# Two-layer block: bidirectional gated recurrence, depthwise convolution, MLPs and modulated norms

A Trainium2 kernel in Tile, and a series of changes to it. Each change is traced through the code, then its result is given.

Activations stay in SBUF with features on partitions and 640 tokens along the free dimension, handled as two column halves. Every large matmul is a sum of three F32R products of high and low parts; `fetch` loads weights in the order of `plan` and splits them, and `linear` runs units and hands each PSUM result to an evacuation function. Layer 0 runs eight heads whose scan stages are interleaved with the projections of the next head, or after the last head with the first gate units, through `scan_slot`; layer 1 runs the gated convolution on DVE from the list `bg`, which `between` and `drain` work off. Modulation vectors come from PE matmuls for layer 0 and from DVE multiply-and-sum calls for layer 1. Tile derives the waits for data from the recorded reads and writes, and a tile takes its slot at its first write.

## The inputs

The reference program's inputs, by name, type and shape:

~~~text
x_prompt: float32 [1, 128, 1024]
x_sample: float32 [1, 512, 1024]
c: float32 [1, 1024]
state_hgrn: float32 [1, 1, 2, 8, 128, 128]
c_ctx: float32 [1024]
w_mod: float32 [2, 1024, 6144]
b_mod: float32 [2, 6144]
norm_mix: float32 [2, 1024]
norm_mlp: float32 [2, 1024]
hgrn_w_in: float32 [1, 1024, 5120]
hgrn_lb_fwd: float32 [1, 1024]
hgrn_lb_bwd: float32 [1, 1024]
hgrn_g_norm: float32 [1, 1024]
hgrn_w_out: float32 [1, 1024, 1024]
conv_w_pw1: float32 [1, 1024, 2048]
conv_w_dw: float32 [1, 31, 1024]
conv_b_dw: float32 [1, 1024]
conv_ln_g: float32 [1, 1024]
conv_ln_b: float32 [1, 1024]
conv_w_pw2: float32 [1, 1024, 1024]
mlp_w1: float32 [2, 1024, 4096]
mlp_w2: float32 [2, 4096, 1024]
final_norm: float32 [1024]
~~~

## The kernel

This version passes the check below.

~~~python
from contextlib import ExitStack
import numpy as np
import concourse.bass as bass
import concourse.tile as tile
from concourse import mybir
from concourse._compat import with_exitstack
F32 = mybir.dt.float32
F32R = mybir.dt.float32r
U8 = mybir.dt.uint8
AF = mybir.ActivationFunctionType
ALU = mybir.AluOpType
PSUM = bass.MemoryType.PSUM
P = 128
D = 1024
KT = D // P
NCTX = 128
NLAT = 512
NT = NCTX + NLAT
HALF = NT // 2
NTILE = NT // P
HEADS = 8
GRID_W = 64
CONV_K = 31
PAD = CONV_K // 2
EPS = 1e-6
K_MAX = float(np.float32(1.0 - 1e-6))
UW = 3 * PAD + NT
YW = NT + PAD
LEVELS = (1, 2, 4, 8, 16, 32, 64)
VEC = {}
_n = 0
for _name, _w in (("c", 16), ("b_mod", 96), ("norm_mix", 16), ("norm_mlp", 16), ("lb", 16), ("g_norm", 8),
                  ("b_dw", 8), ("ln_g", 8), ("ln_b", 8), ("final_norm", 8), ("w_dw", 8 * CONV_K)):
    VEC[_name] = slice(_n, _n + _w)
    _n += _w
NVEC = _n
HW = 336
CUT = 304
CA = 5
CB = 6
COLS = (((0, HALF), (HALF, NT)), ((0, CUT), (CUT, NT)))
def segs(lo, hi):
    r = []
    if lo < NCTX:
        r.append((0, lo, min(hi, NCTX)))
    if hi > NCTX:
        r.append((1, max(lo, NCTX), hi))
    return r
def ap(t, off, dims):
    b = t[:]
    return bass.AP(tensor=b.tensor, offset=b.offset + off, ap=[list(b.ap[0])] + [list(d) for d in dims])
@with_exitstack
def hybrid_step(ctx: ExitStack, tc: tile.TileContext, xt, vec, pos, masks, ident_in, state, c_rows, w_mod0, w_mod1,
                w_in, w_out, w_pw1, w_pw2, w_mlp, y, new_state):
    nc = tc.nc
    act, dve, pe, pool, sync = nc.scalar, nc.vector, nc.tensor, nc.gpsimd, nc.sync
    const = ctx.enter_context(tc.tile_pool(name="const", bufs=1))
    raw = ctx.enter_context(tc.tile_pool(name="raw", bufs=3))
    wpool = ctx.enter_context(tc.tile_pool(name="wpool", bufs=5))
    hpool = ctx.enter_context(tc.tile_pool(name="hpool", bufs=KT))
    mmp = ctx.enter_context(tc.tile_pool(name="mmp", bufs=3, space=PSUM))
    scp = ctx.enter_context(tc.tile_pool(name="scp", bufs=3, space=PSUM))
    axp = ctx.enter_context(tc.tile_pool(name="axp", bufs=2, space=PSUM))
    vt = const.tile([P, NVEC], F32, name="vt")
    pe_t = const.tile([P, 4, 8 + GRID_W], F32, name="pe_t")
    sync.dma_start(pe_t[:], pos)
    ident = const.tile([P, P], F32, name="ident")
    mask = const.tile([P, len(LEVELS) - 1, P // 2], U8, name="mask")
    ones = const.tile([P, P], F32, name="ones")
    pool.memset(ones[:], 1.0)
    eps = const.tile([P, 2], F32, name="eps")
    pool.memset(eps[:, 0:1], EPS)
    pool.memset(eps[:, 1:2], EPS * P)
    def v(name):
        return vt[:, VEC[name]]
    cs = const.tile([P, KT, 32], F32, name="cs")
    pool.memset(cs[:], 0.0)
    csg = const.tile([P, 16], F32, name="csg")
    mod = const.tile([P, 2, 48, 2], F32, name="mod")
    amod = const.tile([P, 2, 2, KT, 2], F32, name="amod")
    def mod_done(layer, j, src):
        bm = ap(vt, VEC["b_mod"].start + layer * 48 + j * 16, [[4, 4], [1, 4], [0, 2]])
        dst = ap(mod, (layer * 48 + j * 16) * 2, [[8, 4], [2, 4], [1, 2]])
        dve.tensor_tensor(dst, src, bm, ALU.add)
        for which in range(2):
            if j != (0, 2)[which]:
                continue
            base = (layer * 48 + (8, 32)[which]) * 2
            nw = VEC[("norm_mix", "norm_mlp")[which]].start + layer * 8
            dve.scalar_tensor_tensor(
                amod[:, layer, which].rearrange("p k s -> p (k s)"), ap(mod, base, [[1, 16]]), 1.0,
                ap(vt, nw, [[1, 8], [0, 2]]), ALU.add, ALU.mult)
    def mod_steps(wmp, j):
        box = {}
        def step(k, hf):
            if k == 0 and hf == 0:
                box["ps"] = axp.tile([P, 512], F32, tag="ax", name="ps_mod")
            ps = box["ps"]
            wm = wmp.tile([P, D], F32, tag="wm", name="wm")
            c0 = j * 2 * D + hf * D
            sync.dma_start(wm[:], w_mod0[k * P:(k + 1) * P, c0:c0 + D])
            for q in range(2):
                g = hf * 2 + q
                pe.matmul(ps[32 * g:32 * g + 32, :], cs[:, k, :], wm[:, q * 512:(q + 1) * 512],
                          start=k == 0, stop=k == KT - 1)
        def finish():
            row = wmp.tile([P, 512], F32, tag="mrow", name="mrow", bufs=1)
            act.copy(row[:], box["ps"][:])
            pt = axp.tile([P, 512], F32, tag="ax", name="pt_mod")
            for b in range(4):
                pe.transpose(pt[:, b * P:(b + 1) * P], row[:, b * P:(b + 1) * P], ident[:])
            mod_done(0, j, ap(pt, 0, [[32, 4], [P, 4], [1, 2]]))
        return [lambda k=k, hf=hf: step(k, hf) for k in range(KT) for hf in range(2)] + [finish]
    def mod_steps_dve(wmp):
        cb = wmp.tile([P, 2, D], F32, name="cb")
        cbs = wmp.tile([P, 2, D], F32, name="cbs")
        raw_m = wmp.tile([P, 48, 2], F32, name="raw_m")
        sync.dma_start(cb[:], c_rows.partition_broadcast(P))
        act.activation(cbs[:], cb[:], AF.Sigmoid)
        pool.tensor_tensor(cbs[:], cbs[:], cb[:], ALU.mult)
        box = {}
        def step(i, s):
            if s == 0:
                box["w"] = wmp.tile([P, D], F32, tag="wm", name="wm1", bufs=3)
                sync.dma_start(box["w"][:], w_mod1[i])
            tc.keep_in_program_order(dve.scalar_tensor_tensor(
                cb[:, s], box["w"][:], 1.0, cbs[:, s], ALU.mult, ALU.mult, accum_out=raw_m[:, i, s:s + 1]))
            if s == 1 and i % 16 == 15:
                mod_done(1, i // 16, ap(raw_m, (i - 15) * 2, [[8, 4], [2, 4], [1, 2]]))
        return [lambda i=i, q=q: step(i, q) for i in range(48) for q in range(2)]
    def mvec(layer, chunk, m, s):
        return mod[:, layer, chunk * 8 + m, s:s + 1]
    MLP = [[[w_mlp[l, c, u] for u in range(16)] for c in range(4)] for l in range(2)]
    PW1 = [w_pw1[u] for u in range(16)]
    PW2 = [w_pw2[u] for u in range(8)]
    plan = [w_in[u] for u in range(40)] + [w_out[u] for u in range(8)]
    plan += MLP[0][0]
    both_n = len(plan)
    plan += MLP[0][1] + MLP[0][2] + MLP[0][3]
    busy = len(plan)
    plan += MLP[0][1][:CA] + PW1 + MLP[0][1][CA:] + MLP[0][2] + MLP[0][3] + PW2 + PW1
    plan += MLP[1][0] + MLP[1][1] + MLP[1][2] + PW2
    calm = len(plan)
    plan += MLP[1][3][:CB] + MLP[1][0] + MLP[1][1] + MLP[1][2] + MLP[1][3][:CB] + MLP[1][3][CB:]
    split_w = []
    pos_w = [0]
    def fetch(upto):
        while len(split_w) < min(upto, len(plan)):
            i = len(split_w)
            rw = raw.tile([P, KT, P], F32, tag="rw", name="rw")
            sync.dma_start(rw[:], plan[i])
            wh = wpool.tile([P, KT, P], F32R, tag="wh", name="wh")
            wl = wpool.tile([P, KT, P], F32R, tag="wl", name="wl")
            act.copy(wh[:], rw[:])
            eng = pool if i < 2 or busy <= i < calm or (both_n <= i < busy and i % 2) else dve
            eng.tensor_tensor(wl[:], rw[:], wh[:].bitcast(F32), ALU.subtract)
            split_w.append((wh, wl))
    def split(src, hi, lo, eng=dve):
        act.copy(hi, src)
        eng.tensor_tensor(lo, src, hi.bitcast(F32), ALU.subtract)
    def new_act(tag):
        return [(hpool.tile([P, HW], F32R, tag=tag + "h", name=tag + "h"),
                 hpool.tile([P, HW], F32R, tag=tag + "l", name=tag + "l")) for _ in range(KT)]
    def unit_k(ps, w, acts, k, n):
        wh, wl = w
        hi, lo = acts[k]
        pe.matmul(ps[:, :n], wh[:, k, :], hi[:, :n], start=k == 0, stop=False)
        pe.matmul(ps[:, :n], wl[:, k, :], hi[:, :n], start=False, stop=False)
        pe.matmul(ps[:, :n], wh[:, k, :], lo[:, :n], start=False, stop=k == KT - 1)
    def half_unit(w, acts, n):
        ps = mmp.tile([P, 512], F32, tag="mm", name="ps_mm")
        for k in range(KT):
            unit_k(ps, w, acts, k, n)
        return ps[:, :n]
    bg = []
    budget = [0.0, 2.4]
    def between():
        budget[0] += budget[1]
        while bg and budget[0] > 0:
            c, f = bg.pop(0)
            budget[0] -= c
            f()
        if not bg:
            budget[0] = 0.0
    def drain(mark=None):
        while bg:
            if mark is not None and mark not in bg:
                break
            bg.pop(0)[1]()
    def linear(n, acts, evac, cols, group=8, after=between, u0=0, done=None):
        first = pos_w[0]
        pos_w[0] += n
        for g0 in range(0, n, group):
            us = range(g0, min(g0 + group, n))
            for half in cols:
                lo, hi = cols[half]
                for u in us:
                    fetch(first + u + 3)
                    evac(u0 + u, half, lo, hi, half_unit(split_w[first + u], acts[half], hi - lo))
                    after()
                if done and g0 + group >= n:
                    done(half)
    def inv_rms(tp, acc, n, scale, col):
        ps = axp.tile([P, 512], F32, tag="ax", name="ps_n")
        pe.matmul(ps[:, :n], ones[:], acc, start=True, stop=True)
        rs = tp.tile([P, HW], F32, tag="rs", name="rs", bufs=2)
        act.activation(rs[:, :n], ps[:, :n], AF.Sqrt, bias=eps[:, col:col + 1], scale=scale)
        dve.reciprocal(rs[:, :n], rs[:, :n])
        return rs
    def rms_stat(tp, xs, n):
        box = {}
        def sq(k):
            if k == 0:
                box["acc"] = tp.tile([P, HW], F32, tag="nacc", name="nacc", bufs=2)
                act.activation(box["acc"][:, :n], xs(0), AF.Square)
            else:
                t = tp.tile([P, HW], F32, tag="nsq", name="nsq", bufs=2)
                act.activation(t[:, :n], xs(k), AF.Square)
                dve.tensor_tensor(box["acc"][:, :n], box["acc"][:, :n], t[:, :n], ALU.add)
        def fin():
            box["rs"] = inv_rms(tp, box["acc"][:, :n], n, 1.0 / D, 0)[:, :n]
        return box, [(0.45, lambda k=k: sq(k)) for k in range(KT)] + [(2.0, fin)]
    def modulate(t, layer, which, k, lo, hi, eng=dve):
        for s, a, b in segs(lo, hi):
            eng.tensor_scalar(t[:, a - lo:b - lo], t[:, a - lo:b - lo], amod[:, layer, which, k, s:s + 1],
                              mvec(layer, 3 * which, k, s), ALU.mult, ALU.add)
    def norm_steps(tp, x, layer, which, acts, lo, hi):
        n = hi - lo
        box, steps = rms_stat(tp, lambda k: x[:, k, lo:hi], n)
        def apply(k):
            t = tp.tile([P, HW], F32, tag="nt", name="nt", bufs=2)
            dve.tensor_tensor(t[:, :n], x[:, k, lo:hi], box["rs"], ALU.mult)
            modulate(t, layer, which, k, lo, hi)
            split(t[:, :n], acts[k][0][:, :n], acts[k][1][:, :n])
        return steps + [(1.2, lambda k=k: apply(k)) for k in range(KT)]
    def residual(x, layer, chunk):
        def evac(u, half, lo, hi, ps):
            for s, a, b in segs(lo, hi):
                dve.scalar_tensor_tensor(x[:, u, a:b], ps[:, a - lo:b - lo], mvec(layer, chunk, u, s),
                                         x[:, u, a:b], ALU.mult, ALU.add)
        return evac
    def load_x(x, engs):
        for k in range(KT):
            sync.dma_start(x[:, k], xt[:, k])
            if k < 4:
                src = ap(pe_t, k * (8 + GRID_W), [[1, 8], [0, GRID_W]])
            else:
                src = ap(pe_t, (k - 4) * (8 + GRID_W) + 8, [[0, 8], [1, GRID_W]])
            xs = x[:, k, NCTX:].rearrange("p (r c) -> p r c", c=GRID_W)
            engs[k % len(engs)].tensor_tensor(xs, xs, src, ALU.add)
    both = {0: COLS[0][0], 1: COLS[0][1]}
    h = {0: new_act("a"), 1: new_act("b")}
    first_ps = [[(mmp, "mm"), (scp, "sc")][half][0].tile([P, 512], F32, tag=("mm", "sc")[half], name=f"ps_f{half}")
                for half in (0, 1) for _ in range(3)]
    with tc.tile_pool(name="start", bufs=1) as st:
        x0 = st.tile([P, KT, NT], F32, name="x0")
        load_x(x0, (dve, pool))
        sync.dma_start(vt[:], vec)
        sync.dma_start(ident[:], ident_in)
        act.activation(csg[:], v("c"), AF.Sigmoid)
        dve.tensor_tensor(cs[:, :, 0:2], v("c").rearrange("p (k s) -> p k s", s=2),
                          csg[:].rearrange("p (k s) -> p k s", s=2), ALU.mult)
        acc = st.tile([P, NT], F32, name="acc0")
        act.activation(acc[:], x0[:, 0], AF.Square)
        for k in range(1, KT):
            t = st.tile([P, NT], F32, tag="sq0", name="sq0", bufs=2)
            act.activation(t[:], x0[:, k], AF.Square)
            dve.tensor_tensor(acc[:], acc[:], t[:], ALU.add)
        rs = [inv_rms(st, acc[:, lo:hi], hi - lo, 1.0 / D, 0) for lo, hi in COLS[0]]
        sel4 = st.tile([P, 2], F32, name="sel4")
        dve.tensor_tensor(sel4[:], ident[:, 0:2], ident[:, 32:34], ALU.add)
        dve.tensor_tensor(sel4[:], sel4[:], ident[:, 64:66], ALU.add)
        dve.tensor_tensor(sel4[:], sel4[:], ident[:, 96:98], ALU.add)
        wv = w_mod0.rearrange("(k p) (c b f) -> c b p k f", p=P, c=6, f=256)
        def first_mods(b):
            wm = st.tile([P, 2, KT, 256], F32, tag="wmb", name="wmb", bufs=3)
            for c in range(2):
                sync.dma_start(wm[:, c], wv[c, b])
            ps = axp.tile([P, 512], F32, tag="ax", name="ps_m0")
            for k in range(KT):
                g = k % 4
                pe.matmul(ps[32 * g:32 * g + 32, :], cs[:, k, :], wm[:, :, k, :], start=k < 4, stop=k >= 4)
            row = st.tile([P, 512], F32, tag="row0", name="row0", bufs=2)
            act.copy(row[:], ps[:])
            pt = axp.tile([P, 8], F32, tag="ax", name="pt_m0")
            for i in range(4):
                pe.matmul(pt[:, 2 * i:2 * i + 2], row[:, i * P:(i + 1) * P], sel4[:], start=True, stop=True)
            m0 = 2 * b
            dve.tensor_tensor(ap(mod, m0 * 2, [[16, 2], [2, 2], [1, 2]]), ap(pt, 0, [[4, 2], [2, 2], [1, 2]]),
                              ap(vt, VEC["b_mod"].start + m0, [[8, 2], [1, 2], [0, 2]]), ALU.add)
            dve.scalar_tensor_tensor(ap(amod, m0 * 2, [[1, 4]]), ap(mod, (8 + m0) * 2, [[1, 4]]), 1.0,
                                     ap(vt, VEC["norm_mix"].start + m0, [[1, 2], [0, 2]]), ALU.add, ALU.mult)
            if b == 0:
                fetch(3)
        def first_norm(b):
            for k in (2 * b, 2 * b + 1):
                for half, (lo, hi) in enumerate(COLS[0]):
                    dve.tensor_tensor(x0[:, k, lo:hi], x0[:, k, lo:hi], rs[half][:, :HALF], ALU.mult)
            for k in (2 * b, 2 * b + 1):
                modulate(x0[:, k], 0, 0, k, 0, NT)
                for half, (lo, hi) in enumerate(COLS[0]):
                    split(x0[:, k, lo:hi], h[half][k][0][:, :HALF], h[half][k][1][:, :HALF], (dve, pool)[half])
        def first_units(b):
            for k in (2 * b, 2 * b + 1):
                for half in range(2):
                    for u in range(3):
                        unit_k(first_ps[3 * half + u], split_w[u], h[half], k, HALF)
        for b in range(5):
            if b < 4:
                first_mods(b)
                first_norm(b)
            if b:
                first_units(b - 1)
        pos_w[0] = 3
        mf = st.tile([P, len(LEVELS) - 1, P // 2], F32, name="mf")
        sync.dma_start(mf[:], masks)
        pool.tensor_copy(mask[:], mf[:])
        lbt = const.tile([P, 16], F32, name="lbt")
        lbe = const.tile([P, 16], F32, name="lbe")
        lbr = const.tile([P, 16], F32, name="lbr")
        dve.tensor_tensor(lbt[:], v("lb"), v("lb"), ALU.subtract)
        act.activation(lbe[:], lbt[:], AF.Exp)
        dve.reciprocal(lbr[:], lbe[:])
        dve.tensor_tensor(lbe[:], lbe[:], lbr[:], ALU.mult)
        dve.tensor_tensor(lbt[:], lbe[:], lbe[:], ALU.subtract)
        dve.tensor_scalar(lbt[:], lbt[:], 0.0, None, ALU.max)
        dve.tensor_scalar(lbt[:], lbt[:], -1.0, 1.0, ALU.mult, ALU.add)
    oright = ExitStack()
    op = oright.enter_context(tc.tile_pool(name="oall", bufs=1, side="right"))
    o_all = op.tile([P, HEADS, NT], F32, name="o_all")
    gp = oright.enter_context(tc.tile_pool(name="gp", bufs=1, side="right"))
    sel = gp.tile([P, 64], F32, name="sel")
    pool.memset(sel[:], 0.0)
    pool.memset(sel[:, 32:33], 1.0)
    rso = gp.tile([P, NT], F32, name="rso")
    def g_evac(u, half, lo, hi, ps):
        g = gp.tile([P, HALF], F32, tag="gs", name="gs", bufs=3)
        o = o_all[:, u, lo:hi]
        act.activation(g[:], ps, AF.Sigmoid)
        dve.tensor_tensor(g[:], ps, g[:], ALU.mult)
        dve.scalar_tensor_tensor(o, g[:], v("g_norm")[:, u:u + 1], o, ALU.mult, ALU.mult)
    def o_squares(ssq, heads):
        for half in range(2):
            for i in heads:
                sq = gp.tile([P, HALF], F32, tag="osq", name="osq", bufs=4)
                act.activation(sq[:], o_all[:, i, half * HALF:(half + 1) * HALF], AF.Square)
                g = i % 4
                pe.matmul(ssq[half][32 * g:32 * g + 32, :HALF], sel[:, 32 - i // 4:64 - i // 4], sq[:],
                          start=i < 4, stop=i >= 4)
    with tc.tile_pool(name="wm0", bufs=2) as wmp, tc.tile_pool(name="hd", bufs=1) as hd:
        KF, QB, KB, QF = 0, NT, 2 * NT, 3 * NT
        TOFF = {}
        off = 0
        for lv in LEVELS[1:] + (128,):
            TOFF[lv] = off
            off += NT // lv
        TW = off
        PARTS = ((0, 3), (3, 2))
        class Head:
            pass
        def proj_evac(hs):
            def evac(u, half, lo, hi, ps):
                if u == 0:
                    if half == 0:
                        hs.q = hd.tile([P, NT], F32, tag="q", name="q", bufs=2)
                    sg = hd.tile([P, HALF], F32, tag="sg", name="sg", bufs=2)
                    act.activation(sg[:], ps, AF.Sigmoid)
                    dve.tensor_tensor(hs.q[:, lo:hi], ps, sg[:], ALU.mult)
                elif u == 1:
                    if half == 0:
                        hs.v = hd.tile([P, NT], F32, tag="v", name="v")
                        hs.a = hd.tile([P, 4, NT], F32, tag="a", name="a", bufs=2)
                    act.copy(hs.v[:, lo:hi], ps)
                else:
                    d = u - 2
                    act.activation(hs.a[:, 2 * d, lo:hi], ps, AF.Sigmoid, scale=-1.0)
                    if half == 1:
                        dve.tensor_scalar(hs.a[:, 2 * d], hs.a[:, 2 * d], lbt[:, 8 * d + hs.i:8 * d + hs.i + 1],
                                          K_MAX, ALU.mult, ALU.min)
            return evac
        HB = P // 2
        def blocks(hs, x, y, evac, other=False):
            ps = scp.tile([P, 512], F32, tag="sc", name="ps_sc")
            for t in range(NTILE):
                for b in range(2):
                    s0 = t * P + b * HB
                    t0 = t * P + (1 - b if other else b) * HB
                    pe.matmul(ps[b * HB:(b + 1) * HB, t * HB:(t + 1) * HB], x[:, s0:s0 + HB], y[:, t0:t0 + HB],
                              start=True, stop=True)
            evac(ps[:, :NTILE * HB].rearrange("p (t c) -> p t c", c=HB))
        def decay(hs, li):
            lv = LEVELS[li]
            a = hs.a
            nb = NT // (2 * lv)
            xy = hd.tile([P, 2, NT], F32, tag="xy", name="xy", bufs=2)
            act.copy(ap(xy, 0, [[2 * lv, 2 * nb], [lv, 2], [1, lv]]),
                     ap(a, 0, [[2 * lv, 2 * nb], [2 * NT + lv, 2], [1, lv]]))
            hs.xy[li] = xy
            base, tt = (NT, hs.g) if lv == 1 else (TW, hs.tot)
            o = 0 if lv == 1 else TOFF[lv]
            fw = ap(a, KF, [[QF - KF + lv, 2], [2 * lv, nb], [1, lv]])
            dve.tensor_tensor(fw, fw, ap(tt, o + 1, [[-1, 2], [2, nb], [0, lv]]), ALU.mult)
            bw = ap(a, QB, [[KB - QB + lv, 2], [2 * lv, nb], [1, lv]])
            dve.tensor_tensor(bw, bw, ap(tt, o + base + 1, [[-1, 2], [2, nb], [0, lv]]), ALU.mult)
            dve.tensor_tensor(ap(hs.tot, TOFF[2 * lv], [[TW, 2], [1, nb]]), ap(tt, o, [[base, 2], [2, nb]]),
                              ap(tt, o + 1, [[base, 2], [2, nb]]), ALU.mult)
        def stage_start(hs):
            a = hs.a
            hs.xy = {}
            hs.g = hd.tile([P, 2, NT], F32, tag="g", name="g")
            hs.tot = hd.tile([P, 2, TW], F32, tag="tot", name="tot")
            for d, (kk, qq) in enumerate(((KF, QF), (KB, QB))):
                dve.tensor_scalar(hs.g[:, d], a[:, kk // NT], -1.0, 1.0, ALU.mult, ALU.add)
                dve.tensor_tensor(a[:, qq // NT], hs.q[:], hs.g[:, d], ALU.mult)
            ks = hd.tile([P, NT], F32, tag="ks", name="ks")
            hs.ks = ks
            dve.tensor_tensor(ks[:], a[:, KF // NT], a[:, KB // NT], ALU.add)
            hs.vt = hd.tile([P, NTILE, P], F32, tag="vt", name="vt_h")
            for t0, n in PARTS:
                ps = scp.tile([P, 512], F32, tag="sc", name="ps_vt")
                for j in range(n):
                    pe.transpose(ps[:, j * P:(j + 1) * P], hs.v[:, (t0 + j) * P:(t0 + j + 1) * P], ident[:])
                act.copy(hs.vt[:, t0:t0 + n], ps[:, :n * P].rearrange("p (t c) -> p t c", c=P))
            decay(hs, 0)
        def score(hs, li):
            if li < 0:
                hs.sc = hd.tile([P, NTILE, HB], F32, tag="scs", name="scs")
                blocks(hs, hs.ks[:], hs.q[:], lambda ps: act.copy(hs.sc[:], ps))
                return
            x, y = hs.xy[li][:, 0], hs.xy[li][:, 1]
            if li < len(LEVELS) - 1:
                blocks(hs, x, y, lambda ps: dve.copy_predicated(hs.sc[:], ap(mask, li * HB, [[0, NTILE], [1, HB]]), ps))
                return
            hs.s = hd.tile([P, NTILE, P], F32, tag="s", name="s")
            def evac(ps):
                for b in range(2):
                    r = slice(b * HB, (b + 1) * HB)
                    act.copy(hs.s[r, :, b * HB:(b + 1) * HB], hs.sc[r])
                    act.copy(hs.s[r, :, (1 - b) * HB:(2 - b) * HB], ps[r])
            blocks(hs, x, y, evac, other=True)
        def stage_level(hs, li):
            score(hs, li - 2)
            decay(hs, li)
        FW_T = (0, 1, 2, 3)
        BW_T = (0, 4, 3, 2)
        def stage_kt(hs):
            score(hs, len(LEVELS) - 2)
            hs.kt = hd.tile([P, 8, P], F32, tag="g", name="kt")
            for d, tiles in enumerate((FW_T, BW_T)):
                ps = scp.tile([P, 512], F32, tag="sc", name="ps_kt")
                for i, t in enumerate(tiles):
                    pe.transpose(ps[:, i * P:(i + 1) * P], hs.a[:, 2 * d, t * P:(t + 1) * P], ident[:])
                act.copy(hs.kt[:, 4 * d:4 * d + 4], ps[:].rearrange("p (t c) -> p t c", c=P))
        def stage_state(hs):
            score(hs, len(LEVELS) - 1)
            hs.st = hd.tile([P, 2, 3, P], F32, tag="st", name="st")
            for d, tiles in enumerate((FW_T, BW_T)):
                ps = scp.tile([P, 512], F32, tag="sc", name="ps_u")
                for i, t in enumerate(tiles):
                    pe.matmul(ps[:, i * P:(i + 1) * P], hs.kt[:, 4 * d + i], hs.vt[:, t], start=True, stop=True)
                ns = hd.tile([P, P], F32, tag="ns", name="ns", bufs=2)
                act.copy(ns[:], ps[:, :P])
                sync.dma_start(new_state[d, hs.i], ns[:])
                for i in range(1, 4):
                    dve.scalar_tensor_tensor(hs.st[:, d, i - 1], hs.si[:, d] if i == 1 else hs.st[:, d, i - 2],
                                             ap(hs.tot, d * TW + TOFF[128] + tiles[i], [[1, 1]]),
                                             ps[:, i * P:(i + 1) * P], ALU.mult, ALU.add)
        def stage_out(hs):
            for t0, n in PARTS:
                ps = scp.tile([P, 512], F32, tag="sc", name="ps_o")
                for j in range(n):
                    t = t0 + j
                    o = ps[:, j * P:(j + 1) * P]
                    pe.matmul(o, hs.vt[:, t], hs.s[:, t], start=True, stop=t == 0)
                    if t:
                        sf = hs.si[:, 0] if t == 1 else hs.st[:, 0, t - 2]
                        sb = hs.si[:, 1] if t == 4 else hs.st[:, 1, 3 - t]
                        pe.matmul(o, sf, hs.a[:, 3, t * P:(t + 1) * P], start=False, stop=False)
                        pe.matmul(o, sb, hs.a[:, 1, t * P:(t + 1) * P], start=False, stop=True)
                act.copy(o_all[:, hs.i, t0 * P:(t0 + n) * P], ps[:, :n * P])
        def stages(hs):
            return [lambda: stage_start(hs)] + [lambda i=i: stage_level(hs, i) for i in range(1, len(LEVELS))] + \
                [lambda: stage_kt(hs), lambda: stage_state(hs), lambda: stage_out(hs)]
        todo, mods = [], []
        for j in (1, 2):
            mods += mod_steps(wmp, j)
        slot = [0, 0]
        NSTAGE = len(LEVELS) + 3
        def scan_slot():
            slot[0] += 1
            while todo and slot[1] * 8 < slot[0] * NSTAGE:
                todo.pop(0)()
                slot[1] += 1
            if mods and slot[2]:
                mods.pop(0)()
        slot.append(0)
        for i in range(HEADS):
            hs = Head()
            hs.i = i
            slot[:] = [0, 0, 1 <= i < 7]
            hs.si = hd.tile([P, 2, P], F32, tag="si", name="si", bufs=2)
            sync.dma_start(hs.si[:], state[:, :, i])
            if i == 0:
                for u in range(3):
                    for half in range(2):
                        proj_evac(hs)(u, half, *both[half], first_ps[3 * half + u][:, :HALF])
                linear(1, h, proj_evac(hs), both, 1, scan_slot, u0=3)
            else:
                linear(4, h, proj_evac(hs), both, 2, scan_slot)
            while todo:
                todo.pop(0)()
            todo = stages(hs)
        while mods:
            mods.pop(0)()
        slot[:] = [0, 0, 0]
        ssq = [axp.tile([P, 512], F32, tag="ax", name=f"ssq{i}") for i in range(2)]
        o_squares(ssq, range(4))
        linear(4, h, g_evac, both, 1, scan_slot)
        while todo:
            todo.pop(0)()
    xpool = ctx.enter_context(tc.tile_pool(name="xpool", bufs=1))
    xr = xpool.tile([P, KT, NT], F32, name="xr")
    tp = ctx.enter_context(tc.tile_pool(name="tp", bufs=1))
    hidp = ctx.enter_context(tc.tile_pool(name="hidp", bufs=KT))
    def new_hid(half):
        t = "cd"[half]
        return [(hidp.tile([P, HW], F32R, tag=t + "h", name=t + "h"),
                 hidp.tile([P, HW], F32R, tag=t + "l", name=t + "l")) for _ in range(KT)]
    load_x(xr, (pool,))
    o_squares(ssq, range(4, 8))
    for half in range(2):
        lo, hi = both[half]
        act.activation(rso[:, lo:hi], ssq[half][:, :HALF], AF.Sqrt, bias=eps[:, 1:2], scale=1.0 / P)
        dve.reciprocal(rso[:, lo:hi], rso[:, lo:hi])
    on = {0: new_hid(0), 1: new_hid(1)}
    def out_head(i, half):
        lo, hi = both[half]
        ps = axp.tile([P, 512], F32, tag="ax", name="ps_rb")
        r = 32 * (i % 4) + i // 4
        pe.matmul(ps[:, :HALF], ident[:, r:r + 1].broadcast_to([P, P]), rso[:, lo:hi], start=True, stop=True)
        o = o_all[:, i, lo:hi]
        dve.tensor_tensor(o, ps[:, :HALF], o, ALU.mult)
        split(o, on[half][i][0][:, :HALF], on[half][i][1][:, :HALF])
    def g_last(u, half, lo, hi, ps):
        g_evac(u, half, lo, hi, ps)
        if u == 4:
            for i in range(4):
                out_head(i, half)
        out_head(u, half)
    linear(4, h, g_last, both, 4, lambda: None, 4)
    oright.close()
    rp = ctx.enter_context(tc.tile_pool(name="rp", bufs=2))
    def hid_evac(hid):
        def evac(u, half, lo, hi, ps):
            n = hi - lo
            r = rp.tile([P, HW], F32, tag="hr", name="hr")
            act.activation(r[:, :n], ps, AF.Relu)
            dve.tensor_tensor(r[:, :n], ps, r[:, :n], ALU.mult)
            split(r[:, :n], hid[half][u][0][:, :n], hid[half][u][1][:, :n])
        return evac
    hid = {}
    def mlp_in(layer, cols, group=8, u0=0, n=KT):
        for half in cols:
            if u0 == 0:
                hid[half] = new_hid(half)
        linear(n, h, hid_evac(hid), cols, group, u0=u0)
    def mlp_out(layer, cols, group=8, done=None):
        linear(8, hid, residual(xr, layer, 5), cols, group, done=done)
    def start_norm(layer, which, half, cols, first=True):
        h[half] = new_act("ab"[half])
        steps = norm_steps(tp, xr, layer, which, h[half], *cols)
        bg[:] = steps + bg if first else bg + steps
        return steps[-1]
    A0, B0 = ({0: COLS[0][0]}, {1: COLS[0][1]})
    A1, B1 = ({0: COLS[1][0]}, {1: COLS[1][1]})
    both1 = {0: COLS[1][0], 1: COLS[1][1]}
    budget[1] = 3.0
    linear(8, on, residual(xr, 0, 2), both, 4, done=lambda half: start_norm(0, 1, half, COLS[0][half], False))
    drain()
    with tc.tile_pool(name="wm1", bufs=1) as wmp:
        bg.extend((1.2, f) for f in mod_steps_dve(wmp))
        budget[1] = 1.8
        mlp_in(0, both, 4)
        mlp_out(0, both, 4)
        budget[1] = 1.2
        for c in (1, 2, 3):
            mlp_in(0, A0)
            mlp_out(0, A0)
        drain()
    cv = ctx.enter_context(tc.tile_pool(name="cv", bufs=1))
    halo = cv.tile([P, KT, 2 * PAD + 1], F32, name="halo")
    ub, gsg = {}, {}
    UA = 3 * PAD + HALF - PAD
    def glu(half):
        def evac(u, _, lo, hi, ps):
            i = u // 2
            if u % 2 == 0:
                gsg[i] = cv.tile([P, HALF], F32, tag="gsg", name="gsg", bufs=2)
                act.activation(gsg[i][:], ps, AF.Sigmoid)
                return
            t = cv.tile([P, 2 * PAD + 1 + HALF + PAD], F32, tag="ub", name="ub", bufs=KT)
            ub[i] = t
            if half == 0:
                pool.memset(t[:, 0:PAD], 0.0)
                pool.memset(t[:, PAD + NCTX:2 * PAD + NCTX], 0.0)
                dve.tensor_tensor(t[:, PAD:PAD + NCTX], ps[:, :NCTX], gsg[i][:, :NCTX], ALU.mult)
                dve.tensor_tensor(t[:, 2 * PAD + NCTX:2 * PAD + HALF], ps[:, NCTX:], gsg[i][:, NCTX:], ALU.mult)
                act.copy(halo[:, i], t[:, HALF - 1:HALF + 2 * PAD])
            else:
                act.copy(t[:, 0:2 * PAD + 1], halo[:, i])
                pool.memset(t[:, 2 * PAD + 1 + HALF:], 0.0)
                dve.tensor_tensor(t[:, 2 * PAD + 1:2 * PAD + 1 + HALF], ps, gsg[i][:], ALU.mult)
            if i % 2:
                bg.extend(conv_steps(half, i - 1))
            if i == KT - 1:
                bg.extend(ln_steps(half))
        return evac
    lnb = {}
    def conv_steps(half, i0):
        n = COLS[1][half][1] - COLS[1][half][0]
        m = n + PAD if half == 0 else n
        box = {}
        def tap(i, j):
            wd = VEC["w_dw"].start + i * CONV_K + j
            w = vt[:, wd:wd + 1]
            u = ub[i]
            if j == 0:
                box[i] = scp.tile([P, 512], F32, tag="sc", name="ps_cv")
                dve.tensor_scalar(box[i][:, :m], u[:, 0:m], w, v("b_dw")[:, i:i + 1], ALU.mult, ALU.add)
            elif j < CONV_K - 1:
                dve.scalar_tensor_tensor(box[i][:, :m], u[:, j:j + m], w, box[i][:, :m], ALU.mult, ALU.add)
            else:
                if i == 0:
                    lnb["y"] = cv.tile([P, KT, HW], F32, tag="yc", name="yc")
                y = lnb["y"]
                for a, b, d in (((0, NCTX, 0), (NCTX + PAD, m, NCTX)) if half == 0 else ((0, m, 0),)):
                    dve.scalar_tensor_tensor(y[:, i, d:d + b - a], u[:, j + a:j + b], w, box[i][:, a:b],
                                             ALU.mult, ALU.add)
                if i == 1:
                    lnb["sum"] = tp.tile([P, HW], F32, tag="nacc", name="lsum", bufs=2)
                    dve.tensor_tensor(lnb["sum"][:, :n], y[:, 0, :n], y[:, 1, :n], ALU.add)
                elif i > 1:
                    dve.tensor_tensor(lnb["sum"][:, :n], lnb["sum"][:, :n], y[:, i, :n], ALU.add)
        return [(0.47, lambda i=i, j=j: tap(i, j)) for j in range(CONV_K) for i in (i0, i0 + 1)]
    def ln_steps(half):
        n = COLS[1][half][1] - COLS[1][half][0]
        h[half] = new_act("ab"[half])
        acts = h[half]
        def mean():
            ps = axp.tile([P, 512], F32, tag="ax", name="ps_mu")
            pe.matmul(ps[:, :n], ones[:], lnb["sum"][:, :n], start=True, stop=True)
            lnb["mu"] = cv.tile([P, HW], F32, tag="mu", name="mu")
            act.activation(lnb["mu"][:, :n], ps[:, :n], AF.Copy, scale=1.0 / D)
        def sub(k):
            dve.tensor_tensor(lnb["y"][:, k, :n], lnb["y"][:, k, :n], lnb["mu"][:, :n], ALU.subtract)
        box, steps = rms_stat(tp, lambda k: lnb["y"][:, k, :n], n)
        def fin(k):
            y = lnb["y"][:, k, :n]
            dve.tensor_tensor(y, y, box["rs"], ALU.mult)
            act.activation(y, y, AF.Silu, bias=v("ln_b")[:, k:k + 1], scale=v("ln_g")[:, k:k + 1])
            split(y, acts[k][0][:, :n], acts[k][1][:, :n])
        return ([(0.5, mean)] + [(0.4, lambda k=k: sub(k)) for k in range(KT)] + steps
                + [(0.8, lambda k=k: fin(k)) for k in range(KT)])
    def pw1(half):
        linear(16, h, glu(half), (A0, B0)[half])
    def pw2(half):
        linear(8, h, residual(xr, 1, 2), (A1, B1)[half])
    budget[1] = 2.4
    m = start_norm(1, 0, 0, COLS[0][0])
    mlp_in(0, B0, n=CA)
    drain(m)
    pw1(0)
    mlp_in(0, B0, u0=CA, n=KT - CA)
    mlp_out(0, B0)
    for c in (2, 3):
        mlp_in(0, B0)
        mlp_out(0, B0)
    drain()
    m = start_norm(1, 0, 1, COLS[0][1])
    pw2(0)
    drain(m)
    m = start_norm(1, 1, 0, COLS[1][0])
    pw1(1)
    drain(m)
    for c in (0, 1, 2):
        mlp_in(1, A1)
        mlp_out(1, A1)
    drain()
    pw2(1)
    m = start_norm(1, 1, 1, COLS[1][1])
    mlp_in(1, A1, n=CB)
    drain(m)
    for c in (0, 1, 2):
        mlp_in(1, B1)
        mlp_out(1, B1)
    mlp_in(1, B1, n=CB)
    mlp_in(1, both1, 2, u0=CB, n=KT - CB)
    def final_norm(half):
        lo, hi = COLS[1][half]
        n = hi - lo
        box, steps = rms_stat(tp, lambda k: xr[:, k, lo:hi], n)
        def out(k):
            dve.scalar_tensor_tensor(xr[:, k, lo:hi], xr[:, k, lo:hi], v("final_norm")[:, k:k + 1], box["rs"],
                                     ALU.mult, ALU.mult)
            sync.dma_start(y[:, k, lo:hi], xr[:, k, lo:hi])
        bg.extend(steps + [(0.5, lambda k=k: out(k)) for k in range(KT)])
    mlp_out(1, both1, 4, final_norm)
    drain()
def _cols(a):
    return a.reshape(-1, P).T
def _pack_w(w, m0=None):
    k, m = w.shape
    return np.ascontiguousarray(w.reshape(k // P, P, m // P, P).transpose(2, 1, 0, 3))
def _consts():
    f = np.float32
    nf = D // 4
    omega = (f(1.0) / (f(10000.0) ** (np.arange(nf, dtype=f) / f(nf)))).astype(f)
    er = np.arange(NLAT // GRID_W, dtype=f)[:, None] * omega
    ec = np.arange(GRID_W, dtype=f)[:, None] * omega
    tr = np.concatenate([np.sin(er), np.cos(er)], -1).astype(f)
    tcol = np.concatenate([np.sin(ec), np.cos(ec)], -1).astype(f)
    pos = np.concatenate([tr.reshape(-1, 4, P).transpose(2, 1, 0), tcol.reshape(-1, 4, P).transpose(2, 1, 0)], 2)
    i = np.arange(P)
    r, t = i[:, None] % (P // 2), i[None, :P // 2]
    masks = np.stack([(r // b // 2 == t // b // 2) & (r // b != t // b) for b in LEVELS[:-1]], 1).astype(f)
    return {"pos": pos, "masks": masks, "ident": np.eye(P, dtype=f)}
def _layout(x):
    x = {k: np.asarray(a) for k, a in x.items()}
    d = {}
    tok = np.concatenate([x["x_prompt"][0], x["x_sample"][0]], 0)
    d["xt"] = tok.T.reshape(KT, P, NT).transpose(1, 0, 2)
    cc = np.stack([x["c_ctx"], x["c"][0]], 0).reshape(2, KT, P).transpose(2, 1, 0).reshape(P, 16)
    wd = x["conv_w_dw"][0].reshape(CONV_K, KT, P).transpose(2, 1, 0).reshape(P, KT * CONV_K)
    d["vec"] = np.concatenate(
        [cc] + [_cols(x[n]) for n in ("b_mod", "norm_mix", "norm_mlp")]
        + [_cols(np.concatenate([x["hgrn_lb_fwd"], x["hgrn_lb_bwd"]], 0))]
        + [_cols(x[n]) for n in ("hgrn_g_norm", "conv_b_dw", "conv_ln_g", "conv_ln_b", "final_norm")] + [wd], 1)
    d.update(_consts())
    d["state"] = x["state_hgrn"][0, 0].transpose(2, 0, 1, 3)
    d["c_rows"] = np.stack([x["c_ctx"], x["c"][0]], 0)
    d["w_mod0"] = x["w_mod"][0]
    d["w_mod1"] = x["w_mod"][1].T.reshape(48, P, D)
    wi = _pack_w(x["hgrn_w_in"][0])
    order = [s * 8 + h for h in range(HEADS) for s in range(4)] + [32 + h for h in range(HEADS)]
    d["w_in"] = wi[order]
    d["w_out"] = _pack_w(x["hgrn_w_out"][0])
    p1 = _pack_w(x["conv_w_pw1"][0])
    d["w_pw1"] = p1[[s * 8 + i for i in range(KT) for s in (1, 0)]]
    d["w_pw2"] = _pack_w(x["conv_w_pw2"][0])
    ml = []
    for l in range(2):
        w1 = _pack_w(x["mlp_w1"][l]).reshape(4, 8, P, KT, P)
        w2 = x["mlp_w2"][l].reshape(4, D, D)
        w2 = np.stack([_pack_w(w2[c]) for c in range(4)], 0)
        ml.append(np.concatenate([w1, w2], 1))
    d["w_mlp"] = np.stack(ml, 0)
    return {k: np.ascontiguousarray(a) for k, a in d.items()}
_INS = ["xt", "vec", "pos", "masks", "ident", "state", "c_rows", "w_mod0", "w_mod1", "w_in", "w_out", "w_pw1", "w_pw2", "w_mlp"]
def kernel(**inputs):
    import concourse.bacc as _bacc
    import concourse.tile as _tile
    from concourse.bass_utils import run_bass_kernel_spmd as _run
    host = _layout(inputs)
    nc = _bacc.Bacc("TRN2", target_bir_lowering=False, num_devices=1)
    args, arrays = [], {}
    for name in _INS:
        a = host[name]
        arrays[f"in_{name}"] = a
        args.append(nc.dram_tensor(f"in_{name}", a.shape, mybir.dt.from_np(a.dtype), kind="ExternalInput").ap())
    args.append(nc.dram_tensor("out_y", (P, KT, NT), F32, kind="ExternalOutput").ap())
    args.append(nc.dram_tensor("out_s", (2, HEADS, P, P), F32, kind="ExternalOutput").ap())
    with _tile.TileContext(nc) as tc:
        hybrid_step(tc, *args)
    r = _run(nc, [arrays], core_ids=[0]).results[0]
    yt = np.asarray(r["out_y"]).transpose(2, 1, 0).reshape(NT, D)
    st = np.asarray(r["out_s"]).reshape(1, 1, 2, HEADS, P, P)
    return yt[None, :NCTX], yt[None, NCTX:], st
~~~

## The check

Each version is built for the chip and then run in the instruction-level simulator with its race detector on. The run must end, and the outputs must be finite and agree with the reference within bounds. A version can fail by a data race (a PSUM bank conflict among them), a semaphore race, a deadlock, NaN or inf, wrong values, a read of memory that it has not written, or a refusal by the build. The simulator fills memory that was never written with NaN and refuses most reads of bytes that still belong to an earlier tile. Tile gives a tile its slot at its first write; tiles of one tag take their slots in the order in which the code first writes them, while other ready work may be reordered; a deadlock over slots is found when the kernel is built.

## Change 1, to the kernel above

~~~diff
--- before.py
+++ after.py
@@ -342,12 +342,12 @@
     def o_squares(ssq, heads):
         for half in range(2):
             for i in heads:
-                sq = gp.tile([P, HALF], F32, tag="osq", name="osq", bufs=4)
+                sq = gp.tile([P, HALF], F32, tag="osq", name="osq", bufs=2)
                 act.activation(sq[:], o_all[:, i, half * HALF:(half + 1) * HALF], AF.Square)
                 g = i % 4
                 pe.matmul(ssq[half][32 * g:32 * g + 32, :HALF], sel[:, 32 - i // 4:64 - i // 4], sq[:],
                           start=i < 4, stop=i >= 4)
-    with tc.tile_pool(name="wm0", bufs=2) as wmp, tc.tile_pool(name="hd", bufs=1) as hd:
+    with tc.tile_pool(name="wm0", bufs=1) as wmp, tc.tile_pool(name="hd", bufs=1) as hd:
         KF, QB, KB, QF = 0, NT, 2 * NT, 3 * NT
         TOFF = {}
         off = 0
@@ -410,7 +410,7 @@
             hs.g = hd.tile([P, 2, NT], F32, tag="g", name="g")
             hs.tot = hd.tile([P, 2, TW], F32, tag="tot", name="tot")
             for d, (kk, qq) in enumerate(((KF, QF), (KB, QB))):
-                dve.tensor_scalar(hs.g[:, d], a[:, kk // NT], -1.0, 1.0, ALU.mult, ALU.add)
+                act.activation(hs.g[:, d], a[:, kk // NT], AF.Copy, bias=1.0, scale=-1.0)
                 dve.tensor_tensor(a[:, qq // NT], hs.q[:], hs.g[:, d], ALU.mult)
             ks = hd.tile([P, NT], F32, tag="ks", name="ks")
             hs.ks = ks
~~~

The change cuts `osq` from four buffers to two and the `wm0` pool from two to one, and computes `hs.g` in `stage_start` with `act.activation` in place of `dve.tensor_scalar`. Two things are to be checked: whether each `wm` and `osq` slot is released by its matmuls before the next tile's first write needs it, and whether `AF.Copy` with `bias=1.0, scale=-1.0` yields one minus `a`.

Each `step` fills `wm` with one `sync.dma_start` and reads it with two matmuls, `q` 0 and 1, before the next `step` is written. Those matmuls need `cs`, finished in the start block, and `ps_mod`, whose `ax` slot is taken at `k == 0 and hf == 0`. With one slot the next load waits for two earlier matmuls, and they wait for no later load. `mrow` already states `bufs=1`. In `o_squares` ACT writes each `sq` and one matmul of the same iteration reads it. With two slots, square n+2 waits for matmul n, which needs only `sel`, its `sq` and `ssq`. Each release stands before the write that needs it.

The Trainium skill (ScalarE: Activation LUTs) gives ACTIVATE as func(scale * in + bias). Copy with `scale=-1.0` and `bias=1.0` therefore yields 1 − a, the value that the multiply by -1.0 and add of 1.0 gave. `hs.g` and `a` are F32. The next `dve.tensor_tensor` and `decay(hs, 0)` read `hs.g`, so Tile makes them wait for ACT.

Verdict: it passes the check.

Result: the version passed the check.

## Change 2, to the kernel above

~~~diff
--- before.py
+++ after.py
@@ -50,7 +50,7 @@
     b = t[:]
     return bass.AP(tensor=b.tensor, offset=b.offset + off, ap=[list(b.ap[0])] + [list(d) for d in dims])
 @with_exitstack
-def hybrid_step(ctx: ExitStack, tc: tile.TileContext, xt, vec, pos, masks, ident_in, state, c_rows, w_mod0, w_mod1,
+def hybrid_step(ctx: ExitStack, tc: tile.TileContext, xt, vec, pos, masks, ident_in, state, c_rows, w_mod0, w_modt,
                 w_in, w_out, w_pw1, w_pw2, w_mlp, y, new_state):
     nc = tc.nc
     act, dve, pe, pool, sync = nc.scalar, nc.vector, nc.tensor, nc.gpsimd, nc.sync
@@ -90,28 +90,7 @@
             dve.scalar_tensor_tensor(
                 amod[:, layer, which].rearrange("p k s -> p (k s)"), ap(mod, base, [[1, 16]]), 1.0,
                 ap(vt, nw, [[1, 8], [0, 2]]), ALU.add, ALU.mult)
-    def mod_steps(wmp, j):
-        box = {}
-        def step(k, hf):
-            if k == 0 and hf == 0:
-                box["ps"] = axp.tile([P, 512], F32, tag="ax", name="ps_mod")
-            ps = box["ps"]
-            wm = wmp.tile([P, D], F32, tag="wm", name="wm")
-            c0 = j * 2 * D + hf * D
-            sync.dma_start(wm[:], w_mod0[k * P:(k + 1) * P, c0:c0 + D])
-            for q in range(2):
-                g = hf * 2 + q
-                pe.matmul(ps[32 * g:32 * g + 32, :], cs[:, k, :], wm[:, q * 512:(q + 1) * 512],
-                          start=k == 0, stop=k == KT - 1)
-        def finish():
-            row = wmp.tile([P, 512], F32, tag="mrow", name="mrow", bufs=1)
-            act.copy(row[:], box["ps"][:])
-            pt = axp.tile([P, 512], F32, tag="ax", name="pt_mod")
-            for b in range(4):
-                pe.transpose(pt[:, b * P:(b + 1) * P], row[:, b * P:(b + 1) * P], ident[:])
-            mod_done(0, j, ap(pt, 0, [[32, 4], [P, 4], [1, 2]]))
-        return [lambda k=k, hf=hf: step(k, hf) for k in range(KT) for hf in range(2)] + [finish]
-    def mod_steps_dve(wmp):
+    def mod_steps(wmp, layer, j0):
         cb = wmp.tile([P, 2, D], F32, name="cb")
         cbs = wmp.tile([P, 2, D], F32, name="cbs")
         raw_m = wmp.tile([P, 48, 2], F32, name="raw_m")
@@ -121,13 +100,13 @@
         box = {}
         def step(i, s):
             if s == 0:
-                box["w"] = wmp.tile([P, D], F32, tag="wm", name="wm1", bufs=3)
-                sync.dma_start(box["w"][:], w_mod1[i])
+                box["w"] = wmp.tile([P, D], F32, tag="wm", name="wm", bufs=2)
+                sync.dma_start(box["w"][:], w_modt[layer * 32 + i - 16 * (1 - layer)])
             tc.keep_in_program_order(dve.scalar_tensor_tensor(
                 cb[:, s], box["w"][:], 1.0, cbs[:, s], ALU.mult, ALU.mult, accum_out=raw_m[:, i, s:s + 1]))
             if s == 1 and i % 16 == 15:
-                mod_done(1, i // 16, ap(raw_m, (i - 15) * 2, [[8, 4], [2, 4], [1, 2]]))
-        return [lambda i=i, q=q: step(i, q) for i in range(48) for q in range(2)]
+                mod_done(layer, i // 16, ap(raw_m, (i - 15) * 2, [[8, 4], [2, 4], [1, 2]]))
+        return [lambda i=i, q=q: step(i, q) for i in range(16 * j0, 48) for q in range(2)]
     def mvec(layer, chunk, m, s):
         return mod[:, layer, chunk * 8 + m, s:s + 1]
     MLP = [[[w_mlp[l, c, u] for u in range(16)] for c in range(4)] for l in range(2)]
@@ -271,11 +250,10 @@
         dve.tensor_tensor(sel4[:], ident[:, 0:2], ident[:, 32:34], ALU.add)
         dve.tensor_tensor(sel4[:], sel4[:], ident[:, 64:66], ALU.add)
         dve.tensor_tensor(sel4[:], sel4[:], ident[:, 96:98], ALU.add)
-        wv = w_mod0.rearrange("(k p) (c b f) -> c b p k f", p=P, c=6, f=256)
         def first_mods(b):
             wm = st.tile([P, 2, KT, 256], F32, tag="wmb", name="wmb", bufs=3)
             for c in range(2):
-                sync.dma_start(wm[:, c], wv[c, b])
+                sync.dma_start(wm[:, c], w_mod0[b, c])
             ps = axp.tile([P, 512], F32, tag="ax", name="ps_m0")
             for k in range(KT):
                 g = k % 4
@@ -482,8 +460,7 @@
             return [lambda: stage_start(hs)] + [lambda i=i: stage_level(hs, i) for i in range(1, len(LEVELS))] + \
                 [lambda: stage_kt(hs), lambda: stage_state(hs), lambda: stage_out(hs)]
         todo, mods = [], []
-        for j in (1, 2):
-            mods += mod_steps(wmp, j)
+        mods += mod_steps(wmp, 0, 1)
         slot = [0, 0]
         NSTAGE = len(LEVELS) + 3
         def scan_slot():
@@ -491,13 +468,14 @@
             while todo and slot[1] * 8 < slot[0] * NSTAGE:
                 todo.pop(0)()
                 slot[1] += 1
-            if mods and slot[2]:
-                mods.pop(0)()
+            for _ in range(slot[2]):
+                if mods:
+                    mods.pop(0)()
         slot.append(0)
         for i in range(HEADS):
             hs = Head()
             hs.i = i
-            slot[:] = [0, 0, 1 <= i < 7]
+            slot[:] = [0, 0, 2 if 1 <= i < 7 else 0]
             hs.si = hd.tile([P, 2, P], F32, tag="si", name="si", bufs=2)
             sync.dma_start(hs.si[:], state[:, :, i])
             if i == 0:
@@ -578,7 +556,7 @@
     linear(8, on, residual(xr, 0, 2), both, 4, done=lambda half: start_norm(0, 1, half, COLS[0][half], False))
     drain()
     with tc.tile_pool(name="wm1", bufs=1) as wmp:
-        bg.extend((1.2, f) for f in mod_steps_dve(wmp))
+        bg.extend((1.2, f) for f in mod_steps(wmp, 1, 0))
         budget[1] = 1.8
         mlp_in(0, both, 4)
         mlp_out(0, both, 4)
@@ -738,8 +716,8 @@
     d.update(_consts())
     d["state"] = x["state_hgrn"][0, 0].transpose(2, 0, 1, 3)
     d["c_rows"] = np.stack([x["c_ctx"], x["c"][0]], 0)
-    d["w_mod0"] = x["w_mod"][0]
-    d["w_mod1"] = x["w_mod"][1].T.reshape(48, P, D)
+    d["w_mod0"] = x["w_mod"][0][:, :2 * D].reshape(KT, P, 2, 4, 256).transpose(3, 2, 1, 0, 4)
+    d["w_modt"] = np.concatenate([x["w_mod"][0].T.reshape(48, P, D)[16:], x["w_mod"][1].T.reshape(48, P, D)], 0)
     wi = _pack_w(x["hgrn_w_in"][0])
     order = [s * 8 + h for h in range(HEADS) for s in range(4)] + [32 + h for h in range(HEADS)]
     d["w_in"] = wi[order]
@@ -755,7 +733,7 @@
         ml.append(np.concatenate([w1, w2], 1))
     d["w_mlp"] = np.stack(ml, 0)
     return {k: np.ascontiguousarray(a) for k, a in d.items()}
-_INS = ["xt", "vec", "pos", "masks", "ident", "state", "c_rows", "w_mod0", "w_mod1", "w_in", "w_out", "w_pw1", "w_pw2", "w_mlp"]
+_INS = ["xt", "vec", "pos", "masks", "ident", "state", "c_rows", "w_mod0", "w_modt", "w_in", "w_out", "w_pw1", "w_pw2", "w_mlp"]
 def kernel(**inputs):
     import concourse.bacc as _bacc
     import concourse.tile as _tile
~~~

The change computes layer 0's later modulation with the DVE multiply-and-accumulate routine used for layer 1, reads both layers from `w_modt`, and repacks `w_mod0`. Two things are to be checked: whether `cb`, `cbs`, `raw_m` and `wm` in `wm0` fit in SBUF beside the other open pools, and whether the `w_modt` index in `step` selects the rows of chunk `i` for each layer.

The pool line still reads `tc.tile_pool(name="wm0", bufs=2)`, and `cb`, `cbs` and `raw_m` state no count of their own, so each takes two slots. Per partition that is 16,384 bytes for `cb`, 16,384 for `cbs`, 768 for `raw_m` and 8,192 for `wm`: 41,728, where `wm` and `mrow` took 10,240. Beside it stand `const` with 6,688 bytes, `raw` 12,288, `wpool` 40,960, `hpool` 43,008, `oall` 20,480 and `gp` 11,776, together 135,200. The Trainium skill (SBUF — State Buffer) gives about 208 KiB usable, 212,992 bytes, so about 36,000 remain after `wm0`.

`hd` opens next on the same line. Its `a` takes 20,480 bytes, `xy` 10,240, and all its tags together 66,272, some 30,000 more than is left.

The index itself is right. For layer 0, `i` from 16 to 47 selects rows 0 to 31; for layer 1, `32 + i` selects rows 32 to 79, as `np.concatenate` stacks them. The kernel still cannot be built, because `hd` finds no room.

Verdict: the build refuses it.

Result: the version was refused by the build.

~~~text
ValueError: Not enough space for pool "hd" with 64.71875 kb per partition, max_allocated=0 in MemoryType.SB. There was 35.0625 kb per partition left
  Pool allocated at kernel.py:328
  line 751, in kernel: hybrid_step(tc, *args)
~~~

## Change 3, to the kernel above

This one passes the check and is taken as given; a later change starts from it.

~~~diff
--- before.py
+++ after.py
@@ -62,6 +62,7 @@
     scp = ctx.enter_context(tc.tile_pool(name="scp", bufs=3, space=PSUM))
     axp = ctx.enter_context(tc.tile_pool(name="axp", bufs=2, space=PSUM))
     vt = const.tile([P, NVEC], F32, name="vt")
+    sync.dma_start(vt[:], vec)
     pe_t = const.tile([P, 4, 8 + GRID_W], F32, name="pe_t")
     sync.dma_start(pe_t[:], pos)
     ident = const.tile([P, P], F32, name="ident")
@@ -76,6 +77,9 @@
     cs = const.tile([P, KT, 32], F32, name="cs")
     pool.memset(cs[:], 0.0)
     csg = const.tile([P, 16], F32, name="csg")
+    act.activation(csg[:], v("c"), AF.Sigmoid)
+    dve.tensor_tensor(cs[:, :, 0:2], v("c").rearrange("p (k s) -> p k s", s=2),
+                      csg[:].rearrange("p (k s) -> p k s", s=2), ALU.mult)
     mod = const.tile([P, 2, 48, 2], F32, name="mod")
     amod = const.tile([P, 2, 2, KT, 2], F32, name="amod")
     def mod_done(layer, j, src):
~~~

## Change 4, on top of change 3

~~~diff
--- before.py
+++ after.py
@@ -156,7 +156,7 @@
             wh = wpool.tile([P, KT, P], F32R, tag="wh", name="wh")
             wl = wpool.tile([P, KT, P], F32R, tag="wl", name="wl")
             act.copy(wh[:], rw[:])
-            eng = pool if i < 2 or busy <= i < calm or (both_n <= i < busy and i % 2) else dve
+            eng = pool if i < 3 or busy <= i < calm else dve
             eng.tensor_tensor(wl[:], rw[:], wh[:].bitcast(F32), ALU.subtract)
             split_w.append((wh, wl))
     def split(src, hi, lo, eng=dve):
@@ -191,7 +191,7 @@
             if mark is not None and mark not in bg:
                 break
             bg.pop(0)[1]()
-    def linear(n, acts, evac, cols, group=8, after=between, u0=0, done=None):
+    def linear(n, acts, evac, cols, group=8, after=between, u0=0):
         first = pos_w[0]
         pos_w[0] += n
         for g0 in range(0, n, group):
@@ -202,8 +202,6 @@
                     fetch(first + u + 3)
                     evac(u0 + u, half, lo, hi, half_unit(split_w[first + u], acts[half], hi - lo))
                     after()
-                if done and g0 + group >= n:
-                    done(half)
     def inv_rms(tp, acc, n, scale, col):
         ps = axp.tile([P, 512], F32, tag="ax", name="ps_n")
         pe.matmul(ps[:, :n], ones[:], acc, start=True, stop=True)
@@ -258,12 +256,8 @@
                 for half in (0, 1) for _ in range(3)]
     with tc.tile_pool(name="start", bufs=1) as st:
         x0 = st.tile([P, KT, NT], F32, name="x0")
+        sync.dma_start(ident[:], ident_in)
         load_x(x0, (dve, pool))
-        sync.dma_start(vt[:], vec)
-        sync.dma_start(ident[:], ident_in)
-        act.activation(csg[:], v("c"), AF.Sigmoid)
-        dve.tensor_tensor(cs[:, :, 0:2], v("c").rearrange("p (k s) -> p k s", s=2),
-                          csg[:].rearrange("p (k s) -> p k s", s=2), ALU.mult)
         acc = st.tile([P, NT], F32, name="acc0")
         act.activation(acc[:], x0[:, 0], AF.Square)
         for k in range(1, KT):
@@ -271,12 +265,15 @@
             act.activation(t[:], x0[:, k], AF.Square)
             dve.tensor_tensor(acc[:], acc[:], t[:], ALU.add)
         rs = [inv_rms(st, acc[:, lo:hi], hi - lo, 1.0 / D, 0) for lo, hi in COLS[0]]
+        for k in range(KT):
+            for half, (lo, hi) in enumerate(COLS[0]):
+                dve.tensor_tensor(x0[:, k, lo:hi], x0[:, k, lo:hi], rs[half][:, :HALF], ALU.mult)
         sel4 = st.tile([P, 2], F32, name="sel4")
         dve.tensor_tensor(sel4[:], ident[:, 0:2], ident[:, 32:34], ALU.add)
         dve.tensor_tensor(sel4[:], sel4[:], ident[:, 64:66], ALU.add)
         dve.tensor_tensor(sel4[:], sel4[:], ident[:, 96:98], ALU.add)
         wv = w_mod0.rearrange("(k p) (c b f) -> c b p k f", p=P, c=6, f=256)
-        def first_mods(b):
+        for b in range(4):
             wm = st.tile([P, 2, KT, 256], F32, tag="wmb", name="wmb", bufs=3)
             for c in range(2):
                 sync.dma_start(wm[:, c], wv[c, b])
@@ -294,27 +291,16 @@
                               ap(vt, VEC["b_mod"].start + m0, [[8, 2], [1, 2], [0, 2]]), ALU.add)
             dve.scalar_tensor_tensor(ap(amod, m0 * 2, [[1, 4]]), ap(mod, (8 + m0) * 2, [[1, 4]]), 1.0,
                                      ap(vt, VEC["norm_mix"].start + m0, [[1, 2], [0, 2]]), ALU.add, ALU.mult)
-            if b == 0:
-                fetch(3)
-        def first_norm(b):
-            for k in (2 * b, 2 * b + 1):
-                for half, (lo, hi) in enumerate(COLS[0]):
-                    dve.tensor_tensor(x0[:, k, lo:hi], x0[:, k, lo:hi], rs[half][:, :HALF], ALU.mult)
-            for k in (2 * b, 2 * b + 1):
+            for k in (m0, m0 + 1):
                 modulate(x0[:, k], 0, 0, k, 0, NT)
                 for half, (lo, hi) in enumerate(COLS[0]):
                     split(x0[:, k, lo:hi], h[half][k][0][:, :HALF], h[half][k][1][:, :HALF], (dve, pool)[half])
-        def first_units(b):
-            for k in (2 * b, 2 * b + 1):
+            if b == 0:
+                fetch(3)
+            for k in (m0, m0 + 1):
                 for half in range(2):
                     for u in range(3):
                         unit_k(first_ps[3 * half + u], split_w[u], h[half], k, HALF)
-        for b in range(5):
-            if b < 4:
-                first_mods(b)
-                first_norm(b)
-            if b:
-                first_units(b - 1)
         pos_w[0] = 3
         mf = st.tile([P, len(LEVELS) - 1, P // 2], F32, name="mf")
         sync.dma_start(mf[:], masks)
@@ -568,25 +554,27 @@
             if u0 == 0:
                 hid[half] = new_hid(half)
         linear(n, h, hid_evac(hid), cols, group, u0=u0)
-    def mlp_out(layer, cols, group=8, done=None):
-        linear(8, hid, residual(xr, layer, 5), cols, group, done=done)
-    def start_norm(layer, which, half, cols, first=True):
+    def mlp_out(layer, cols, group=8):
+        linear(8, hid, residual(xr, layer, 5), cols, group)
+    def start_norm(layer, which, half, cols):
         h[half] = new_act("ab"[half])
-        steps = norm_steps(tp, xr, layer, which, h[half], *cols)
-        bg[:] = steps + bg if first else bg + steps
-        return steps[-1]
+        bg[:0] = norm_steps(tp, xr, layer, which, h[half], *cols)
+        return bg_last(KT + 1 + KT)
+    def bg_last(n):
+        return bg[n - 1]
     A0, B0 = ({0: COLS[0][0]}, {1: COLS[0][1]})
     A1, B1 = ({0: COLS[1][0]}, {1: COLS[1][1]})
     both1 = {0: COLS[1][0], 1: COLS[1][1]}
-    budget[1] = 3.0
-    linear(8, on, residual(xr, 0, 2), both, 4, done=lambda half: start_norm(0, 1, half, COLS[0][half], False))
-    drain()
+    linear(8, on, residual(xr, 0, 2), both, 4)
+    ma = start_norm(0, 1, 0, COLS[0][0])
+    drain(ma)
+    mb = start_norm(0, 1, 1, COLS[0][1])
+    drain(mb)
     with tc.tile_pool(name="wm1", bufs=1) as wmp:
         bg.extend((1.2, f) for f in mod_steps_dve(wmp))
-        budget[1] = 1.8
+        budget[1] = 1.4
         mlp_in(0, both, 4)
         mlp_out(0, both, 4)
-        budget[1] = 1.2
         for c in (1, 2, 3):
             mlp_in(0, A0)
             mlp_out(0, A0)
@@ -699,17 +687,17 @@
         mlp_out(1, B1)
     mlp_in(1, B1, n=CB)
     mlp_in(1, both1, 2, u0=CB, n=KT - CB)
-    def final_norm(half):
+    mlp_out(1, both1, 4)
+    for half in range(2):
         lo, hi = COLS[1][half]
         n = hi - lo
         box, steps = rms_stat(tp, lambda k: xr[:, k, lo:hi], n)
-        def out(k):
+        for _, f in steps:
+            f()
+        for k in range(KT):
             dve.scalar_tensor_tensor(xr[:, k, lo:hi], xr[:, k, lo:hi], v("final_norm")[:, k:k + 1], box["rs"],
                                      ALU.mult, ALU.mult)
             sync.dma_start(y[:, k, lo:hi], xr[:, k, lo:hi])
-        bg.extend(steps + [(0.5, lambda k=k: out(k)) for k in range(KT)])
-    mlp_out(1, both1, 4, final_norm)
-    drain()
 def _cols(a):
     return a.reshape(-1, P).T
 def _pack_w(w, m0=None):
~~~

The change drops the repeated `vt` and `cs` setup, merges the opening stages into one loop, reassigns `fetch` engines, and replaces `done` callbacks with `start_norm` plus `drain`, and a direct final norm. Two things are to be checked: whether `bg_last(KT + 1 + KT)` returns the norm's last step, and whether `split_w` and `h` are written before each `unit_k` of the merged loop reads them.

`rms_stat` returns 8 `sq` steps and one `fin`, and `norm_steps` adds 8 `apply` steps: 17. `bg[:0] =` puts them in front, so `bg_last(KT + 1 + KT)` returns `bg[16]`, the last `apply`. `drain(ma)` pops until that entry is gone, which issues all eight pairs of `h[0]`; `drain(mb)` does this for `h[1]` before `mlp_in(0, both, 4)`. The last `start_norm` fills an empty list and is drained, and the direct final norm calls its steps at once, so no step is left behind.

In the merged loop, `vt` and `cs` have their single setup at the top, and the multiply by `rs` covers all `k` before the loop. For each `b`, DVE writes `mod` and `amod` for `m0` and `m0 + 1`, then `modulate` and `split` write `h[half][k]` for these two `k`, and only then `unit_k` reads them. `fetch(3)` at `b == 0` fills `split_w[0]` to `split_w[2]` before the first `unit_k`. These three pairs fit the five `wpool` slots, and no other fetch occurs inside the loop. Each operand's writer precedes its matmul.

Verdict: it passes the check.

Result: the version passed the check.

## Change 5, on top of change 1

~~~diff
--- before.py
+++ after.py
@@ -410,7 +410,7 @@
             hs.g = hd.tile([P, 2, NT], F32, tag="g", name="g")
             hs.tot = hd.tile([P, 2, TW], F32, tag="tot", name="tot")
             for d, (kk, qq) in enumerate(((KF, QF), (KB, QB))):
-                act.activation(hs.g[:, d], a[:, kk // NT], AF.Copy, bias=1.0, scale=-1.0)
+                dve.tensor_scalar(hs.g[:, d], a[:, kk // NT], -1.0, 1.0, ALU.mult, ALU.add)
                 dve.tensor_tensor(a[:, qq // NT], hs.q[:], hs.g[:, d], ALU.mult)
             ks = hd.tile([P, NT], F32, tag="ks", name="ks")
             hs.ks = ks
~~~

The change computes `hs.g` in `stage_start` with `dve.tensor_scalar` again, leaving the smaller `osq` and `wm0` buffer counts in place. Two things are to be checked: whether the single slot of tag `g`, shared with `kt`, is released by the previous head before `dve` first writes `hs.g`, and whether the single `wm` slot can always be released with this DVE order.

Tag `g` has one slot, and a head uses it twice: for `hs.g` in `stage_start` and for `kt` in `stage_kt`. `hs.g` is last read in `decay(hs, 0)`, where `lv == 1` selects it. `kt`, filled by two ACT copies, is last read by the eight matmuls of `stage_state`. The head loop empties `todo` before `todo = stages(hs)`, so those matmuls stand in the code before the next head's `dve.tensor_scalar`. They need `kt`, `hs.vt` and `sc` slots released by earlier instructions, and nothing from the next `stage_start`, so the wait closes no circle. The instruction gives -1.0 × a + 1.0, which is 1 − a.

A `wm` tile has one load and two matmuls, all in one `step`. The matmuls read `cs` and `wm` and write `ps_mod`; none of these is touched by the DVE write of `hs.g`. After the start block DVE meets this chain only in `mod_done`, which reads `pt_mod` after the 16 steps of a `j`. `ps_mod` is released by the ACT copy into `mrow`, and `ps_mod` and `pt_mod` fit the two `ax` slots. For its slot each load after the first waits on two earlier PE instructions.

Verdict: it passes the check.

Result: the version passed the check.
